# A change to a kernel

A Trainium2 kernel in raw Bass. Each change is traced through the code before it is run; then its result is given, and at the end why.

## The inputs

From the reference program:

~~~python
D_MODEL = 1024
BATCH = 1
SEQ = 1024
DEPTH = 1
CHUNK = 64
D_MIX = D_MODEL
HEAD_DIM = 64
D_A = D_MIX // 2
D_B = D_MIX - D_A
N_HEADS_A = D_A // HEAD_DIM
N_HEADS_B = D_B // HEAD_DIM
N_IDX_HEADS = 16
IDX_DIM = 64
TOPK_MAX = 256
ROPE_THETA = 500000.0
ROT_DIM = HEAD_DIM // 4
IDX_ROT_DIM = IDX_DIM // 4
RET_THETA = 10000.0
Q_BLOCK = 128
N_GROUPS = 4
EXPERTS_PER_GROUP = 8
N_EXPERTS = N_GROUPS * EXPERTS_PER_GROUP
TOP_K_FINE = 2
D_EXPERT = D_MODEL // 2
MOE_BLOCK = 128
EPS = 1e-6
SPLITS = (D_A, D_A, D_A, N_IDX_HEADS * IDX_DIM, IDX_DIM, N_IDX_HEADS, D_B, D_B, D_B, D_B)
D_IN = sum(SPLITS)
kernel_name = 'hybrid_dsa_retention_hmoe_block'
_drawn_inputs = setup_inputs
def setup_inputs(seed: int = 0) -> dict:
    key = jax.random.key(seed)
    ks = jax.random.split(key, 16)
    nrm = jax.random.normal
    D = D_MODEL
    x = nrm(ks[0], (BATCH, SEQ, D), jnp.float32)
    c = nrm(ks[1], (BATCH, D), jnp.float32)
    offs = jax.random.randint(ks[2], (BATCH, 1), 0, 4096)
    positions = (offs + jnp.arange(SEQ)[None, :]).astype(jnp.int32)
    w_ada = nrm(ks[3], (DEPTH, D, 6 * D), jnp.float32) * (0.5 * D ** -0.5)
    b_ada = 0.01 * nrm(ks[4], (DEPTH, 6 * D), jnp.float32)
    g_norm_mix = 1.0 + 0.01 * nrm(ks[5], (DEPTH, D), jnp.float32)
    w_in = nrm(ks[6], (DEPTH, D, D_IN), jnp.float32) * D ** -0.5
    w_o = nrm(ks[7], (DEPTH, D_MIX, D), jnp.float32) * D_MIX ** -0.5
    g_norm_ffn = 1.0 + 0.01 * nrm(ks[8], (DEPTH, D), jnp.float32)
    w_router_group = nrm(ks[9], (DEPTH, D, N_GROUPS), jnp.float32) * D ** -0.5
    w_router_expert = nrm(ks[10], (DEPTH, N_GROUPS, D, EXPERTS_PER_GROUP), jnp.float32) * D ** -0.5
    w_up = nrm(ks[11], (DEPTH, N_EXPERTS, D, D_EXPERT), jnp.float32) * D ** -0.5
    w_gate = nrm(ks[12], (DEPTH, N_EXPERTS, D, D_EXPERT), jnp.float32) * D ** -0.5
    w_down = nrm(ks[13], (DEPTH, N_EXPERTS, D_EXPERT, D), jnp.float32) * D_EXPERT ** -0.5
    g_norm_final = 1.0 + 0.01 * nrm(ks[14], (D,), jnp.float32)
    return {'x': x, 'c': c, 'positions': positions, 'w_ada': w_ada, 'b_ada': b_ada,
            'g_norm_mix': g_norm_mix, 'w_in': w_in, 'w_o': w_o, 'g_norm_ffn': g_norm_ffn,
            'w_router_group': w_router_group, 'w_router_expert': w_router_expert,
            'w_up': w_up, 'w_gate': w_gate, 'w_down': w_down, 'g_norm_final': g_norm_final}
def setup_inputs(seed=0):
    import zlib
    import numpy as np
    out = dict(_drawn_inputs(seed))
    spreads = {}
    factors = {'g_norm_mix': 3.696, 'g_norm_ffn': 3.459, 'g_norm_final': 5.791}
    for name, (base, spread) in spreads.items():
        noise = np.random.default_rng([zlib.crc32(name.encode()), seed]).standard_normal(out[name].shape)
        drawn = base * np.exp(spread * noise) if base else spread * noise
        out[name] = jnp.asarray(drawn.astype(out[name].dtype))
    for name, factor in factors.items():
        out[name] = (out[name] * factor).astype(out[name].dtype)
    return out
~~~

## The kernel

This version passes the check below. Parts that the changes do not touch are left out, as marked.

~~~python
from contextlib import ExitStack
import numpy as np
import concourse.bass as bass
from concourse import mybir
F32 = mybir.dt.float32
F32R = mybir.dt.float32r
I32 = mybir.dt.int32
ALU = mybir.AluOpType
ACT = mybir.ActivationFunctionType
X_AXIS = mybir.AxisListType.X
P = 128
D = 1024
S = 1024
T = S // P
KD = D // P
HD = 64
# ... lines 17 to 21 left out
NE = NG * EPG
FE = 512
KF = FE // P
EPS = 1e-6
D_IN = 4688
MAX_ITEMS = 2 * S // P + NE
HALF = KD * FE // 2
TBL = MAX_ITEMS + 2
# ... lines 30 to 32 left out
B_SPEND = (6.0, 5.0, 6.0)
MIX_SPEND = 5.0
HEADS_SPEND = (2.4, 3.2, 0, 0, 0, 0, 0, 0)
# ... lines 36 to 41 stand in the diff
PI_LO = float(np.float32(TWO_PI - PI_HI - PI_MID))
PI_IN = 3.1415925
CHUNKS_A = (("qi0", 1536, 512), ("qi1", 2048, 512), ("kiwi", 2560, 80), ("qa", 0, 512),
# ... lines 45 to 51 left out
def constant_table():
    p = np.arange(P)
    parts = {}
    parts["ident"] = np.eye(P)
    parts["before"] = (p[:, None] < p[None, :])
    parts["causal"] = (p[None, :] >= p[:, None])
    inv_a = np.float32(500000.0) ** (-np.arange(8, dtype=np.float32) / np.float32(8))
    inv_b = np.float32(10000.0) ** (-np.arange(32, dtype=np.float32) / np.float32(32))
    parts["invf"] = np.tile(np.concatenate([inv_a, inv_b])[None], (P, 1))
    lg = np.log1p(-np.exp2(-5.0 - np.arange(HB)))
    parts["kfac"] = np.exp(-(p[:, None] + 1.0) * lg[None]) * HD ** -0.5
    parts["xi"] = np.exp((p[:, None] + 1.0) * lg[None])
    parts["carry"] = np.tile(np.repeat(np.exp(P * lg), HD)[None], (P, 1))
    parts["unseen"] = np.tile(np.where(p < HD, 1.0, 0.0)[:, None], (1, HD))
# ... lines 66 to 72 stand in the diff
        off += a.shape[1]
    return np.ascontiguousarray(np.concatenate([np.asarray(a, np.float32) for a in parts.values()], 1)), at
CONST, CONST_AT = constant_table()
class Own:
    def __init__(self, engine, step):
        self.engine, self.step, self.count = engine, step, {}
        self.last = None
    def go(self, instruction, sem=None):
        sem = sem or self.step
        instruction.then_inc(sem, 1)
        self.count[sem.name] = self.count.get(sem.name, 0) + 1
        self.last = (sem, self.count[sem.name])
    def wait(self):
        self.engine.wait_ge(*self.last)
    def __call__(self, instruction, sem=None):
        self.go(instruction, sem)
        self.wait()
def block_kernel(nc, x, ccol, pos, w_ada, b_cols, b_gt1, b_sc2, b_sh2, b_gt2, g_cols, g_ffn, g_final, w_in, w_o, w_router,
                 w_up, w_gate, w_down, const, out):
    ctx = ExitStack()
    with ctx:
        def sb(name, shape, dt=F32):
            return ctx.enter_context(nc.sbuf_tensor(name, shape, dt))
        def sem(name):
            return ctx.enter_context(nc.semaphore(name))
        def sems(name, n):
            return [sem(f"{name}{i}") for i in range(n)]
        q_dram = nc.dram_tensor("q_dram", (P, 4, S), F32).ap()
# ... lines 101 to 107 stand in the diff
        BIG = sb_before("BIG", [P, 24576])
        hT = BIG[:, 0:8192].rearrange("p (k s) -> p k s", k=KD)
        ring = [BIG[:, 8192 + 4096 * i:8192 + 4096 * (i + 1)].rearrange("p (k c) -> p k c", k=KD) for i in range(2)]
        qiT = BIG[:, 16384:24576].rearrange("p (j s) -> p j s", j=8)
        ada_slot = [BIG[:, 8192:16384].rearrange("p (k c) -> p k c", k=KD),
                    BIG[:, 16384:24576].rearrange("p (k c) -> p k c", k=KD)]
        ada_late = [BIG[:, a:a + 4096].rearrange("p (k c) -> p k c", k=KD) for a in (0, 4096, 20480)]
        wb = [ring[0], ring[1],
              BIG[:, 16384:20480].rearrange("p (k c) -> p k c", k=KD),
              BIG[:, 20480:24576].rearrange("p (k c) -> p k c", k=KD)]
        wo = BIG[:, 8192:16384].rearrange("p (k c) -> p k c", k=KD)
# ... lines 119 to 125 left out
        raw = sb("raw", [P, 6, HALF])
        whi = sb("whi", [P, 4, HALF], F32R)
        wlo = sb("wlo", [P, 4, HALF], F32R)
        gt2 = sb("gt2", [P, D])[:, :]
        hhi = sb("hhi", [P, KF, P], F32R)
        hlo = sb("hlo", [P, KF, P], F32R)
        sb("spare", [P, 4096])
        xhi = sb("xhi", [P, 2, KD, P], F32R)
        xlo = sb("xlo", [P, 2, KD, P], F32R)
        sb("spare2", [P, ACC_ALL - 4096])
        cst = sb("cst", [P, CONST.shape[1]])
        ones = sb("ones", [P, P])
        WK = sb("WK", [P, 10000])
        late_sum = [BIG[:, a:a + 512] for a in (17408, 17920)] + [WK[:, 512 * m:512 * m + 512] for m in range(4)]
        def c(name):
            a, b = CONST_AT[name]
            return cst[:, a:b]
        ident = c("ident")
        cc = sb("cc", [P, KD])
        bc = sb("bc", [P, 2, KD])
        gc = sb("gc", [P, KD])
        mod = sb("mod", [P, 2, KD])
        posi = sb("posi", [P, T], I32)
# ... lines 149 to 155 stand in the diff
        cosT, sinT, nsinT = tab[:, 0], tab[:, 1], tab[:, 2]
        def work(spec):
            out_, off = {}, 0
            for name, shape in spec:
                n = int(np.prod(shape))
                v = WK[:, off:off + n]
                if len(shape) == 2:
                    v = v.rearrange("p (a b) -> p a b", a=shape[0])
                elif len(shape) == 3:
                    v = v.rearrange("p (a b c) -> p a b c", a=shape[0], b=shape[1])
                out_[name] = v
                off += n
            assert off <= 10000, off
            return out_
        W0 = work([("sq", (D,)), ("mac", (2, D)), ("dg", (512,)), ("ang", (T, 40)), ("k", (T, 40)), ("r", (T, 40)), ("c", (T, 40))])
        WA = work([("tmp", (3, 512)), ("s1", (128,)), ("s2", (128,)), ("trq", (2, 512)), ("R", (3, 1024))])
        WB = work([("qA", (2, 512)), ("kA", (2, 512)), ("qB", (512,)), ("kB", (512,)), ("v", (2, 512)),
                   ("g", (2, 512)), ("qBD", (4, 2, P)), ("kT", (4, P)), ("st", (4, P)),
                   ("y", (2, 512)), ("sq", (512,))])
        WB["S"] = KV[:, 8192:9216].rearrange("p (h n) -> p h n", h=HB)
        Wk = KV[:, 9216:10240]
        m8 = sb("m8", [P, 8])[:, :]
        WC = work([("sums", (4, 512)), ("S", (3, 1024)), ("PT", (2, 512)),
                   ("y", (512,)), ("yb", (512,)), ("yT", (8, P)), ("bias01", (256,)), ("wr", (8 * 36,)),
                   ("sq", (D,))])
# ... lines 181 to 186 left out
        WC["h2T"] = WC["yT"]
        WR = work([("e1", (T, NE)), ("e2", (T, NE)), ("A", (T, NE)), ("pre", (T, NE)), ("V", (T, NE)),
                   ("tmp", (T, NE)), ("f", (T, 8)), ("f2", (T, 8)), ("o1", (T, 8)), ("o2", (T, 8)),
# ... lines 190 to 209 stand in the diff
        f_ms = [small[:, 55 + s:56 + s] for s in range(2)]
        f_rs = [small[:, 57 + s:58 + s] for s in range(2)]
        PS = ctx.enter_context(nc.psum_tensor("PS", [P, 8, 512], F32))
# ... lines 213 to 219 left out
        G = Signals()
# ... lines 221 to 232 left out
        LATE = (("gt1", 2), ("sc2", 4), ("sh2", 3), ("gt2", 5))
        LATE_SLOT = (0, 1, 2, 0, 2, 0, 2, 0)
# ... lines 235 to 237 left out
        def tile(t):
            return slice(P * t, P * (t + 1))
# ... lines 240 to 268 left out
        TAIL = 2
        GATE, DOWN, UP = (0, 1), (2, 3), (4, 5)
        def place(i, s, q):
            if s == TAIL:
                return 6 * i + (q - 4), q
            if isinstance(i, int) and i == 0:
                return (q, q) if q in GATE else (q - 2, q - 2)
            return 6 * i + (q - 2), (2 + 6 * s + q) % 4
        def known(i, below):
            return isinstance(i, int) and i < below
        PEELED = 3
        MOST_ROUNDS = (MAX_ITEMS - PEELED - 1) // 2
# ... lines 281 to 287 left out
        def count(rounds):
            return 2 * rounds + PEELED + 1
        block = ctx.enter_context(nc.Block())
        @block.sync
        def _(sp):
# ... lines 293 to 295 left out
            for t in range(T):
                sp.dma_start(xall[:, t, :], x_v[t]).then_inc(G(f"ld_x{t}"), 16)
            for s, part in enumerate((1, 0)):
                for h in range(2):
                    sp.dma_start(ada_slot[s][:, 4 * h:4 * h + 4], wada_v[:, part, 4 * h:4 * h + 4])\
                        .then_inc(G(f"slot{2 * s + h}"), 16)
# ... lines 302 to 336 left out
            for i in range(T):
# ... lines 338 to 340 left out
                if i >= 1:
                    sp.wait_ge(G("c_ytr"), i)
                sp.dma_start(WC["yb"], yb_dram[tile(i), :]).then_inc(G("ld_yb"), 16)
                if i >= 1:
                    sp.wait_ge(G("c_x1"), i)
                    sp.dma_start(x1_dram[tile(i - 1), :], WC["x"]).then_inc(G("st_x1"), 16)
# ... lines 347 to 350 left out
                    sp.dma_start(xn_dram[tile(i - 1), :], WC["sq"]).then_inc(G("st_xn"), 16)
                    sp.wait_ge(G("st_x1"), 16 * i)
# ... lines 353 to 358 left out
            sp.dma_start(gt2, b_gt2).then_inc(G("ld_gt2"), 16)
            sp.wait_ge(G("c_x1"), T)
            sp.dma_start(x1_dram[tile(T - 1), :], WC["x"]).then_inc(G("st_x1"), 16)
            sp.wait_ge(G("c_xn"), T)
            sp.dma_start(xn_dram[tile(T - 1), :], WC["sq"]).then_inc(G("st_xn"), 16)
            sp.wait_ge(G("st_x1"), 16 * T)
            sp.wait_ge(G("r_items"), 1)
            sp.wait_ge(G("b7_ready"), len(uses7))
            rounds = nc.sync.value_load(items[0:1, 63:64], min_val=1, max_val=MOST_ROUNDS)
            def half(item, i, s, q):
                expert = nc.sync.value_load(items[0:1, item:item + 1] if isinstance(item, int) else
                                            items[0:1, bass.ds(item, 1)], min_val=0, max_val=NE - 1)
                src = (wg_v, wd_v, wu_v)[q // 2][bass.ds(expert, 1)].squeeze(0)
                h = q % 2
                if q in DOWN:
# ... lines 374 to 376 left out
                if not known(i, 1) and not (known(i, 2) and q in DOWN):
                    sp.wait_ge(G("m_lo"), place(i - 1, 0, q)[0] + 1)
                sp.dma_start(dst, src).then_inc(G(f"ld_e{q}"), 16)
            def step(i, s, last):
                for q in GATE:
                    half(i, i, s, q)
                if not known(i, 1):
                    for q in DOWN:
                        half(i - 1, i, s, q)
                for q in UP:
                    half(i, i, s, q)
# ... lines 388 to 416 stand in the diff
            own(tt(small[:, 8:16], small[:, 0:8], expo[:, :], ALU.pow), G("pool_rstd"))
            for t in range(T):
# ... lines 419 to 425 left out
            def b_root(t):
                pool.wait_ge(G("b_ms"), t + 1)
                own(tt(small[:, 40:48], small[:, 32:40], expo[:, :], ALU.pow), G("b_rs"))
            for t in range(T):
# ... lines 430 to 435 left out
                own(tt(k3, k3, c("kfac").unsqueeze(2).to_broadcast([P, HB, HD]), ALU.mult), G("b_kr"))
                if t >= 1:
                    b_root(t - 1)
            def load_late(m):
                n, h = divmod(m, 2)
                slot = LATE_SLOT[m]
                if slot in LATE_SLOT[:m]:
                    pool.wait_ge(G("late_sum"), max(k for k in range(m) if LATE_SLOT[k] == slot) + 1)
                pool.dma_start(ada_late[slot], wada_v[:, LATE[n][1], :, 512 * h:512 * h + 512])\
                    .then_inc(G(f"ld_late{slot}"), 16)
# ... lines 446 to 453 left out
            for kind, n in order:
                for m in {("late", 0): (3, 4), ("mix", 0): (5,), ("late", 1): (6,), ("late", 2): (7,)}.get((kind, n), ()):
                    load_late(m)
# ... lines 457 to 475 stand in the diff
                    if not known(i, 1):
                        pool.wait_ge(G("m_xtr"), i)
# ... lines 478 to 503 stand in the diff
            own = Own(act, G("act_step"))
            A = nc.scalar.activation
            for t in range(T):
                act.wait_ge(G(f"ld_x{t}"), 16)
                own(A(W0["sq"], xall[:, t, :], ACT.Square, accum_out=small[:, 16 + t:17 + t]), G("act_sq"))
# ... lines 509 to 511 left out
            own.go(A(flat(sinT), flat(W0["r"]), ACT.Sin))
            own.go(A(flat(nsinT), flat(W0["r"]), ACT.Sin, scale=-1.0))
            own(A(flat(cosT), flat(W0["c"]), ACT.Sin), G("rope_tab"))
            for t in range(T):
                act.wait_ge(G("xt_ready"), t + 1)
# ... lines 517 to 529 stand in the diff
                act.wait_ge(G("a_proj"), u + 1)
                if name == "va":
# ... lines 532 to 536 left out
                        act.wait_ge(G("a_tr"), m - 2)
                    dst = WA["tmp"][:, m % 3, 0:w]
# ... lines 539 to 546 stand in the diff
                act.wait_ge(G("sc_ready"), u + 1)
                if u >= 3:
                    act.wait_ge(G("sc_acc"), u - 2)
                own.go(A(WA["R"][:, u % 3, 0:K], PS[:, b:b + 2, :].rearrange("p b c -> p (b c)")[:, 0:K], ACT.Relu),
# ... lines 551 to 553 left out
            def b_evacuate(t):
# ... lines 555 to 558 left out
                own.go(A(WB["qBD"][0:64, :, 0, :], pq[0:64], ACT.Copy))
                own.go(A(WB["qBD"][64:128, :, 1, :], pq[64:128], ACT.Copy), G("b_qbd"))
                act.wait_ge(G("b_trk"), t + 1)
                own.go(A(WB["kT"], PS[:, 5, :].rearrange("p (j n) -> p j n", j=4), ACT.Copy), G("b_kT"))
            act.wait_ge(G("sc_acc"), NU)
            for t in range(T):
# ... lines 565 to 568 left out
                own.go(A(WB["v"][:, t % 2], PS[:, 2, :], ACT.Copy), G("b_v"))
                act.wait_ge(G("b_proj"), 4 * t + 4)
                own.go(A(WB["g"][:, t % 2], PS[:, 3, :], ACT.Silu), G("b_g"))
# ... lines 572 to 575 left out
            for kind, i in order:
                if kind == "heads":
                    i, lo, hi = i
                    K = cols_of(i)
                    for h in range(lo, hi + 1):
                        u = HA * i + h
                        if h < hi:
                            act.wait_ge(G("c_soft"), u + 1)
                            S_ = WC["S"][:, u % 3, 0:K]
                            own.go(A(S_, S_, ACT.Exp, bias=nmax[:, u % 4:u % 4 + 1], scale=-1.0,
                                     accum_out=ssum[:, i % 2, h:h + 1]), G("c_exp"))
                        if h > lo:
                            for g in range(groups(i)):
# ... lines 589 to 593 left out
                                own.go(A(WC["PT"][:, n % 2, 0:w], PS[:, 4 + n % 2, 0:w], ACT.Copy), G("c_pt"))
                if kind == "mix":
                    act.wait_ge(G("c_ytr"), i + 1)
                    own.go(A(WC["yT"], PS[:, 4:6, :].rearrange("p b (k n) -> p (b k) n", k=4), ACT.Copy), G("c_yT"))
                if kind == "norm":
# ... lines 599 to 602 left out
                    own.go(A(WC["sq"], WC["x"], ACT.Square, accum_out=small[:, 52:53]), G("c_sq"))
                if kind == "route":
                    act.wait_ge(G("c_htr"), i + 1)
                    own.go(A(WC["h2T"], PS[:, 4:6, :].rearrange("p b (k n) -> p (b k) n", k=4), ACT.Copy), G("c_h2"))
            act.wait_ge(G("r_arg"), 1)
            own.go(A(flat(WR["cg"]), flat(WR["cg"]), ACT.Exp))
            own(A(WR["e2x"], WR["e2x"], ACT.Exp), G("r_exp"))
            act.wait_ge(G("r_done"), 1)
            rounds = nc.scalar.value_load(items[0:1, 63:64], min_val=1, max_val=MOST_ROUNDS)
            def high(i, s, q):
                n, slot = place(i, s, q)
                act.wait_ge(G(f"ld_e{q}"), 16 * i + 16 if q not in DOWN else 16 * i)
                if not (isinstance(n, int) and n < 4):
                    act.wait_ge(G("m_used"), n - 3)
                nc.scalar.activation(whi[:, slot], raw[:, q], ACT.Copy).then_inc(G("m_hi"), 1)
            def high_rows(i, s):
# ... lines 619 to 633 stand in the diff
                    .then_inc(G("m_hhi"), 1)
            def step(i, s, last):
                if not known(i, 1):
                    high_hidden(i - 1)
                high(i, s, UP[0])
                act.wait_ge(G("m_used"), place(i, s, GATE[1])[0] + 1)
                if not known(i, 1):
                    act.wait_ge(G("m_h"), i)
                nc.scalar.activation(WM["hs"], PS[:, 2, :], ACT.Silu).then_inc(G("m_silu"), 1)
                high(i, s, UP[1])
# ... lines 644 to 655 stand in the diff
            for q in GATE:
# ... lines 657 to 678 stand in the diff
            V = nc.vector
            def own_columns(bank, scratch, at, h, signal):
                s3 = scratch.rearrange("p (k n) -> p k n", k=4)
                own(V.tensor_tensor(s3, PS[:, bank, :].rearrange("p (k n) -> p k n", k=4),
                                    ident.unsqueeze(1).to_broadcast([P, 4, P]), ALU.mult), signal)
# ... lines 684 to 688 left out
            own(V.tensor_tensor(W0["ang"], posf[:, :].unsqueeze(2).to_broadcast([P, T, 40]),
                                c("invf").unsqueeze(1).to_broadcast([P, T, 40]), ALU.mult))
# ... lines 691 to 700 left out
            own(V.tensor_scalar(small[:, 0:8], small[:, 16:24], 1.0 / D, EPS, ALU.mult, ALU.add), G("dve_ms"))
            dve.wait_ge(G("pool_rstd"), 1)
            for t in range(T):
                own.go(V.tensor_scalar(xall[:, t, :], xall[:, t, :], small[:, 8 + t:9 + t], None, ALU.mult),
                       G("xn_ready"))
            for n in range(2 * KD):
                s, k = divmod(n, KD)
                mac = W0["mac"][:, s]
                if n % 4 == 0:
                    dve.wait_ge(G(f"slot{n // 4}"), 16)
# ... lines 711 to 779 left out
            own.wait()
# ... lines 781 to 806 left out
            def late_sums(parts):
                for m in parts:
                    slot = LATE_SLOT[m]
                    w_, total = ada_late[slot], late_sum[m % 6]
                    dve.wait_ge(G(f"ld_late{slot}"), 16 * LATE_SLOT[:m + 1].count(slot))
# ... lines 812 to 843 left out
            own.wait()
# ... lines 845 to 868 left out
                    own.go(V.tensor_tensor(WB["S"][:, 4 * half:4 * half + 4],
                                           PS[:, 6 + half, :].rearrange("p (h n) -> p h n", h=4),
                                           c("causal").unsqueeze(1).to_broadcast([P, 4, P]), ALU.mult),
                           G("b_sm") if half else None)
# ... lines 873 to 913 left out
            def negated_logits(u):
# ... lines 915 to 922 left out
                own.go(V.tensor_tensor_reduce(
                    out=WC["S"][:, u % 3, 0:K], in0=PS[:, b:b + 2, :].rearrange("p b c -> p (b c)")[:, 0:K],
                    in1=bias, scale=-HD ** -0.5, scalar=3.0e38, op0=ALU.add, op1=ALU.min,
                    accum_out=nmax[:, u % 4:u % 4 + 1]), G("c_soft"))
            negated_logits(0)
            negated_logits(1)
            for kind, i in order:
# ... lines 930 to 939 left out
                if kind == "late":
                    row = LATE[i][0]
# ... lines 942 to 953 left out
                if kind == "rows":
# ... lines 955 to 957 left out
                    if i >= 1:
                        dve.wait_ge(G("c_ytr"), i)
# ... lines 960 to 972 left out
                        own(V.tensor_tensor(WC["sq"][:, part], PS[:, 7, :], WC["gt1"][:, part], ALU.mult),
                            G("b7_free"))
# ... lines 975 to 981 left out
                    own(V.scalar_tensor_tensor(WC["sq"], WC["x"], small[:, 49:50], WC["sc2"], ALU.mult, ALU.mult))
                    own(V.tensor_tensor(WC["sq"], WC["sq"], WC["sh2"], ALU.add), G("c_xn"))
# ... lines 984 to 986 left out
            dve.wait_ge(G("st_x1"), 16 * T)
# ... lines 988 to 1014 left out
            for e, o in (("e1", "o1"), ("e2", "o2")):
                own(V.tensor_tensor(WR[e].rearrange("p t (g e) -> p t g e", g=NG),
                                    WR["G"].unsqueeze(3).to_broadcast([P, T, NG, EPG]),
                                    WR[o].unsqueeze(2).to_broadcast([P, T, NG, EPG]), ALU.mult))
            own(V.tensor_tensor(WR["A"], WR["e1"], WR["e2"], ALU.add))
            own(V.memset(WR["pre"][:, 0], 0.0))
            for t in range(1, T):
                own(V.tensor_tensor(WR["pre"][:, t], WR["pre"][:, t - 1], WR["A"][:, t - 1], ALU.add))
            own(V.tensor_tensor(WR["cnt"], WR["pre"][:, T - 1], WR["A"][:, T - 1], ALU.add), G("r_dve"))
# ... lines 1024 to 1028 left out
            for k in range(1, T):
                own(V.scalar_tensor_tensor(nb, WR["cnt"], float(P * k), nb, ALU.is_gt, ALU.add))
            own(V.tensor_copy(ends[:, 0], nb))
            for n, step in enumerate((1, 2, 4, 8, 16)):
# ... lines 1033 to 1036 left out
            it2 = WR["it"][0:1, 0:MAX_ITEMS * NE].rearrange("p (i e) -> p i e", i=MAX_ITEMS)
            own(V.tensor_tensor(it2, end[0:1].unsqueeze(1).to_broadcast([1, MAX_ITEMS, NE]),
                                c("iota")[0:1, 0:MAX_ITEMS].unsqueeze(2).to_broadcast([1, MAX_ITEMS, NE]),
                                ALU.is_le))
            own(V.tensor_reduce(WR["ef"][0:1, 0:MAX_ITEMS], it2, X_AXIS, ALU.add))
            own(V.tensor_scalar(WR["ef"][0:1, 0:MAX_ITEMS], WR["ef"][0:1, 0:MAX_ITEMS], float(NE - 1), None,
                                ALU.min))
            own(V.tensor_scalar(WR["h"][0:1, 0:MAX_ITEMS // 2], c("even")[0:1, :], end[0:1, NE - 1:NE], None,
                                ALU.is_lt))
            own(V.tensor_reduce(WR["h"][0:1, 32:33], WR["h"][0:1, 0:MAX_ITEMS // 2], X_AXIS, ALU.add))
            own(V.tensor_scalar(WR["h"][0:1, 32:33], WR["h"][0:1, 32:33], (PEELED + 1) / 2, None, ALU.subtract))
            own(V.tensor_copy(items[0:1, 0:MAX_ITEMS], WR["ef"][0:1, 0:MAX_ITEMS]))
            own(V.tensor_copy(items[0:1, 63:64], WR["h"][0:1, 32:33]), G("r_items"))
            own(V.tensor_tensor(WR["start"], end, nb, ALU.subtract))
            own(V.scalar_tensor_tensor(WR["V"], WR["start"].unsqueeze(1).to_broadcast([P, T, NE]), float(P), rank,
                                       ALU.mult, ALU.add))
# ... lines 1053 to 1059 stand in the diff
            it3 = WR["it"][:, 0:768].rearrange("p (r k) -> p r k", r=16)
            own(V.tensor_scalar(WR["h48"], c("iota")[:, 1:49], float(P), None, ALU.mult))
            own(V.tensor_tensor(it3, row16.unsqueeze(2).to_broadcast([P, 16, 48]),
# ... lines 1063 to 1078 stand in the diff
                dve.wait_ge(G("m_hi"), n + 1)
                V.tensor_tensor(wlo[:, slot], raw[:, q], whi[:, slot].bitcast(F32), ALU.subtract)\
                    .then_inc(G("m_lo"), 1)
            def low_rows(i, s):
                dve.wait_ge(G("m_xhi"), i + 1)
                V.tensor_tensor(xlo[:, s], PS[:, 0:2, :].rearrange("p b (k n) -> p (b k) n", k=4),
                                xhi[:, s].bitcast(F32), ALU.subtract).then_inc(G("m_xlo"), 1)
            def low_hidden(i):
# ... lines 1087 to 1096 stand in the diff
                low(i, s, UP[0])
                low(i, s, UP[1])
                if not last:
# ... lines 1100 to 1111 stand in the diff
            for q in GATE:
# ... lines 1113 to 1138 stand in the diff
            mm, tr = nc.tensor.matmul, nc.tensor.transpose
            def turn_rows(rows, bank):
                for k in range(KD):
                    last = tr(PS[:, bank + k // 4, P * (k % 4):P * (k % 4) + P], rows[:, P * k:P * k + P], ident)
# ... lines 1143 to 1150 left out
            for s in range(2):
                pe.wait_ge(G("mac_done"), s + 1)
                for h in range(2):
                    last = mm(PS[:, 2 * s + h, :], ones[:, :], W0["mac"][:, s, 512 * h:512 * h + 512], start=True,
# ... lines 1155 to 1281 left out
            for kind, i in order:
# ... lines 1283 to 1304 left out
                if kind == "late":
                    for h in range(2):
                        pe.wait_ge(G("late_sum"), 2 * i + h + 1)
                        bank7(("late", i, h))
                        mm(PS[:, 7, :], ones[:, :], late_sum[(2 * i + h) % 6], start=True, stop=True)\
                            .then_inc(G("b7_ready"), 1)
                if kind == "mix":
# ... lines 1312 to 1317 left out
                    last.then_inc(G("c_ytr"), 1)
                    pe.wait_ge(G("c_yT"), i + 1)
                    pe.wait_ge(G("ld_wo"), 16)
                    for h in range(2):
                        bank7(("mix", i, h))
                        for k in range(KD):
                            last = mm(PS[:, 7, :], WC["yT"][:, k, :], wo[:, k, 512 * h:512 * h + 512], start=(k == 0),
                                      stop=(k == KD - 1))
                        last.then_inc(G("b7_ready"), 1)
                if kind == "route":
                    pe.wait_ge(G("c_xn"), i + 1)
                    turn_rows(WC["sq"], 4).then_inc(G("c_htr"), 1)
# ... lines 1330 to 1332 left out
                    for k in range(KD):
                        last = mm(PS[:, 7, 0:36], WC["h2T"][:, k, :], WC["wr"][:, 36 * k:36 * k + 36],
                                  start=(k == 0), stop=(k == KD - 1))
                    last.then_inc(G("b7_ready"), 1)
            pe.wait_ge(G("r_dve"), 1)
            rank = PS[:, 0, 0:256]
            mm(rank, c("before"), WR["A"].rearrange("p t e -> p (t e)"), start=True, stop=False)
# ... lines 1340 to 1348 stand in the diff
                pe.wait_ge(G(f"ld_rows{s}"), 8 * (i - s) + 16)
                if not known(i, 1):
                    pe.wait_ge(G("m_xlo"), i)
                spread = WM["Xg"][:, s].rearrange("p (n k) -> p k n", k=KD)
                for k in range(KD):
                    last = tr(PS[:, k // 4, P * (k % 4):P * (k % 4) + P], spread[:, k], ident)
                last.then_inc(G("m_xtr"), 1)
            def split_product(out_, x_hi, x_lo, w_hi, w_lo, first, final):
                mm(out_, x_hi, w_hi, start=first, stop=False)
                mm(out_, x_hi, w_lo, start=False, stop=False)
                return mm(out_, x_lo, w_hi, start=False, stop=final)
            def rows_half(i, s, q, bank):
                n, slot = place(i, s, q)
                pe.wait_ge(G("m_lo"), n + 1)
                h = q % 2
                for k in range(4):
                    part = slice(512 * k, 512 * k + 512)
                    last = split_product(PS[:, bank, :], xhi[:, s, 4 * h + k], xlo[:, s, 4 * h + k],
                                         whi[:, slot, part], wlo[:, slot, part], h == 0 and k == 0, h == 1 and k == 3)
                last.then_inc(G("m_used"), 1)
            def turn_hidden(i):
                pe.wait_ge(G("m_h"), i + 1)
                spread = WM["h"].rearrange("p (n k) -> p k n", k=KF)
                for k in range(KF):
                    last = tr(PS[:, 4, P * k:P * k + P], spread[:, k], ident)
                last.then_inc(G("m_htr"), 1)
# ... lines 1375 to 1381 stand in the diff
                    pe.wait_ge(G("m_lo"), n + 1)
                    for h in range(2):
                        for k in range(2):
                            part = slice(1024 * k + 512 * h, 1024 * k + 512 * h + 512)
                            kk = 2 * (q % 2) + k
                            last = split_product(PS[:, 5 + h, :], hhi[:, kk], hlo[:, kk], whi[:, slot, part],
                                                 wlo[:, slot, part], kk == 0, kk == KF - 1)
                    last.then_inc(G("m_used"), 1)
            def step(i, s, last):
                pe.wait_ge(G("m_xlo"), i + 1)
                if not known(i, 1):
                    pe.wait_ge(G("m_silu"), i)
                rows_half(i, s, GATE[0], 2)
                if not known(i, 1):
# ... lines 1396 to 1399 left out
                if not known(i, 1):
                    down(i, s)
                    pe.wait_ge(G("m_h"), i)
# ... lines 1403 to 1405 left out
            steps(pe, rounds, step)
            turn_hidden(count(rounds) - 1)
            down(count(rounds), TAIL)
_OUT = "out_dram"
def kernel(**inputs):
    import concourse.bacc as _bacc
    from concourse.bass_utils import run_bass_kernel_spmd as _run
    a = {k: np.asarray(v) for k, v in inputs.items()}
    def cols(v):
        return v.reshape(KD, P).T
    b = a["b_ada"][0].reshape(6, D)
# ... lines 1417 to 1448 left out
~~~

## The check

Each version is built for the chip and then run in the instruction-level simulator with its race detector on. The run must end, and the outputs must be finite and agree with the reference within bounds. A version can fail by a data race, a semaphore race, a deadlock, NaN or inf, wrong values, a read of memory that it has not written, or a refusal by the build. The simulator fills memory that was never written with NaN and refuses most reads of bytes that still belong to an earlier tile.

## Change 1, to the kernel above

~~~diff
--- before.py
+++ after.py
@@ -36,6 +36,7 @@
 TAKEN = -3.4e38
 NEG_LOGIT = -1.0e30
 ROUND = 12582912.0
+NO_TOKEN = 4096
 TWO_PI = 2.0 * np.pi
 PI_HI = 6.28125
 PI_MID = float(np.float32(np.round((TWO_PI - PI_HI) * 2**20) / 2**20))
@@ -66,7 +67,7 @@
     parts["desc"] = np.tile(np.arange(8, 0, -1)[None], (P, 1))
     parts["iota"] = np.tile(np.arange(P)[None], (P, 1))
     parts["even"] = np.tile(2 * np.arange(MAX_ITEMS // 2)[None], (P, 1))
-    parts["token"] = p[:, None] + P * np.arange(T)[None]
+    parts["token"] = p[:, None] + P * np.arange(T)[None] - NO_TOKEN
     at, off = {}, 0
     for name, a in parts.items():
         at[name] = (off, off + a.shape[1])
@@ -101,7 +102,6 @@
         yb_dram = nc.dram_tensor("yb_dram", (S, DMIX), F32).ap()
         x1_dram = nc.dram_tensor("x1_dram", (S, D), F32).ap()
         xn_dram = nc.dram_tensor("xn_dram", (S, D), F32).ap()
-        y_dram = nc.dram_tensor("y_dram", (MAX_ITEMS * P, D), F32).ap()
         before = ExitStack()
         def sb_before(name, shape):
             return before.enter_context(nc.sbuf_tensor(name, shape, F32))
@@ -149,7 +149,6 @@
         posf = sb("posf", [P, T])
         tab = sb("tab", [P, 3, T, 40])
         wsc = sb("wsc", [P, T, NIH])
-        zero = sb("zero", [P, 512])
         small = sb("small", [P, 64])
         expo = sb("expo", [P, 8])
         L = sb("L", [P, T, 36])
@@ -190,20 +189,19 @@
                    ("ca", (T, 8)), ("G", (T, NG)), ("cg", (T, NG)), ("m", (T,)), ("gm", (T,)), ("t1", (T,)),
                    ("t2", (T,)), ("e2x", (T,)), ("cnt", (NE,)), ("nb", (NE,)), ("ends", (2, NE)), ("start", (NE,)),
                    ("row", (2, T)), ("q", (2, T)), ("r", (2, T)), ("h48", (48,)), ("it", (MAX_ITEMS * NE,)),
-                   ("ohp", (2, P)), ("ohi", (2, 64)), ("ef", (64,)), ("h", (64,))])
-        WM = work([("Xg", (2, D)), ("xT", (KD, P)), ("h", (FE,)), ("hs", (FE,)), ("Y", (2, D))])
-        NF = 4
+                   ("ef", (64,)), ("h", (64,))])
+        WR["ohp"] = WK[:, 6312:6312 + 16 * P].rearrange("p (r n) -> p r n", r=16)
+        WR["ohi"] = WK[:, 8360:8360 + 16 * 2 * TBL].rearrange("p (r a n) -> p r a n", r=16, a=2)
+        WM = work([("h", (FE,)), ("hs", (FE,)), ("gap", (1192,)), ("Y", (2, D)), ("Xg", (2, D))])
         raw_all = raw[:, :, :].rearrange("p q c -> p (q c)")
-        WF = {name: [raw_all[:, D * (NF * n + s):D * (NF * n + s + 1)] for s in range(NF)]
-              for n, name in enumerate(("y1", "y2"))}
-        WF["sq"] = raw_all[:, 8 * D:9 * D]
-        WF["x"] = [WK[:, 6144 + D * s:6144 + D * (s + 1)] for s in range(2)] + \
-            [raw_all[:, D * s:D * (s + 1)] for s in (9, 10)]
-        WF["gf"] = WK[:, 8192:8192 + D]
+        WF = {"x": [raw_all[:, D * t:D * t + D] for t in range(T)], "sq": raw_all[:, 8 * D:9 * D],
+              "gf": WK[:, 8360:8360 + D]}
         sw = sb("sw", [P, 2, T])
-        srow = sb("srow", [P, 2, T], I32)
         tbl = sb("tbl", [P, TBL], I32)
-        gidx = sb("gidx", [P, 2 * NF], I32)
+        gidx = sb("gidx", [P, 2], I32)
+        sidx = sb("sidx", [P, 2], I32)
+        tw = sb("tw", [P, TBL])
+        wcol = sb("wcol", [P, 2])
         ssum = sb("ssum", [P, 2, 8])
         nmax = sb("nmax", [P, 4])
         items = sb("items", [1, 64], I32)
@@ -388,29 +386,22 @@
                 if known(i, 1):
                     sp.wait_ge(G("r_done"), 1)
                     sp.dma_start(WF["gf"], g_final).then_inc(G("ld_gf"), 16)
-                    for t in range(2):
-                        sp.dma_start(WF["x"][t], x1_dram[tile(t), :]).then_inc(G(f"ld_x{t}"), 16)
             steps(sp, rounds, step)
             for q in DOWN:
                 half(count(rounds) - 1, count(rounds), TAIL, q)
             sp.wait_ge(G("m_end"), 1)
-            for t in range(2, NF):
+            for t in range(T):
                 sp.dma_start(WF["x"][t], x1_dram[tile(t), :]).then_inc(G(f"ld_x{t}"), 16)
             for t in range(T):
                 sp.wait_ge(G("f_out"), t + 1)
-                sp.dma_start(out[tile(t), :], WF["x"][t % NF]).then_inc(G(f"slot{t % NF}"), 16)
-                n = t - 1 + NF
-                if NF <= n < T:
-                    sp.wait_ge(G(f"slot{n % NF}"), 16 + 16 * (n // NF))
-                    sp.dma_start(WF["x"][n % NF], x1_dram[tile(n), :]).then_inc(G(f"ld_x{n}"), 16)
-            for s in range(NF):
-                sp.wait_ge(G(f"slot{s}"), 16 + 16 * (T // NF))
+                sp.dma_start(out[tile(t), :], WF["x"][t]).then_inc(G(f"slot{t % 4}"), 16)
+            for s in range(4):
+                sp.wait_ge(G(f"slot{s}"), 16 + 16 * (T // 4))
         @block.gpsimd
         def _(pool):
             own = Own(pool, G("pool_step"))
             tt = nc.gpsimd.tensor_tensor
             own.go(nc.gpsimd.memset(expo[:, :], -0.5))
-            own(nc.gpsimd.memset(zero[:, :], 0.0), G("pool_zeros"))
             own(nc.gpsimd.memset(ones[:, :], 1.0), G("pool_ones"))
             own(nc.gpsimd.memset(KV[:, 8192:10240], 0.0), G("pool_zero"))
             pool.wait_ge(G("dve_ms"), 1)
@@ -457,19 +448,35 @@
                 if kind == "norm":
                     pool.wait_ge(G("c_ms"), n + 1)
                     own(tt(small[:, 49:50], small[:, 48:49], expo[:, 0:1], ALU.pow), G("c_rs"))
+            pool.wait_ge(G("c_ytr"), T)
+            own(nc.gpsimd.memset(WM["Xg"], 0.0), G("xg_clear"))
             pool.wait_ge(G("r_done"), 1)
             pool.wait_ge(G("st_xn"), 16 * T)
+            pool.wait_ge(G("st_x1"), 16 * T)
             rounds = nc.gpsimd.value_load(items[0:1, 63:64], min_val=1, max_val=MOST_ROUNDS)
             def take_index(column, s):
                 nc.gpsimd.tensor_copy(gidx[:, s:s + 1], column).then_inc(G("m_idx"), 1)
             def gather(s):
                 nc.gpsimd.indirect_dma_start(
                     out=WM["Xg"][:, s], out_offset=None, in_=xn_dram,
-                    in_offset=bass.IndirectOffsetOnAxis(ap=gidx[:, s:s + 1], axis=0)).then_inc(G(f"ld_rows{s}"), 16)
+                    in_offset=bass.IndirectOffsetOnAxis(ap=gidx[:, s:s + 1], axis=0),
+                    bounds_check=S - 1, oob_is_err=False).then_inc(G(f"ld_rows{s}"), 16)
+            def add_rows(s):
+                nc.gpsimd.indirect_dma_start(
+                    out=x1_dram, out_offset=bass.IndirectOffsetOnAxis(ap=sidx[:, s:s + 1], axis=0),
+                    in_=WM["Y"][:, s], in_offset=None, bounds_check=S - 1, oob_is_err=False,
+                    compute_op=ALU.add).then_inc(G(f"st_y{s}"), 16)
+            def column(table, i):
+                return table[:, i:i + 1] if known(i, PEELED + 1) else table[:, bass.ds(i, 1)]
+            def take_place(i, s):
+                nc.gpsimd.tensor_copy(sidx[:, s:s + 1], column(tbl, i)).then_inc(G("m_place"), 1)
+            def take_weight(i, s):
+                nc.gpsimd.tensor_copy(wcol[:, s:s + 1], column(tw, i)).then_inc(G("m_w"), 1)
             for i in range(2):
                 take_index(tbl[:, i:i + 1], i)
             pool.wait_ge(G("m_idx"), 2)
             gather(0)
+            take_weight(0, 0)
             def step(i, s, last):
                 if not last:
                     pool.wait_ge(G("m_idx"), i + 2)
@@ -478,26 +485,25 @@
                     pool.wait_ge(G(f"ld_rows{s}"), 8 * (i - s) + 16)
                     take_index(tbl[:, i + 2:i + 3] if known(i, PEELED) else tbl[:, bass.ds(i + 2, 1)], s)
                     gather(1 - s)
+                if not known(i, 1):
+                    pool.wait_ge(G("m_place"), i)
+                    if not known(i, 2):
+                        pool.wait_ge(G(f"st_y{s}"), 8 * (i - s))
+                    pool.wait_ge(G("m_yd"), i)
+                    add_rows(1 - s)
+                take_place(i, s)
+                if not last:
+                    take_weight(i + 1, 1 - s)
             steps(pool, rounds, step)
+            pool.wait_ge(G("m_place"), count(rounds))
+            pool.wait_ge(G("st_y0"), 8 * count(rounds))
+            pool.wait_ge(G("m_yd"), count(rounds))
+            add_rows(1)
             pool.wait_ge(G("m_end"), 1)
             def f_root(t):
                 pool.wait_ge(G("f_ms"), t + 1)
                 own(tt(f_rs[t % 2], f_ms[t % 2], expo[:, 0:1], ALU.pow), G("f_rs"))
-            def gather_pair(t):
-                s = t % NF
-                if t >= NF:
-                    pool.wait_ge(G("f_sum"), t - NF + 1)
-                for e, name in enumerate(("y1", "y2")):
-                    column = gidx[:, 2 * s + e:2 * s + e + 1]
-                    own(nc.gpsimd.tensor_copy(column, srow[:, e, t:t + 1]))
-                    nc.gpsimd.indirect_dma_start(
-                        out=WF[name][s], out_offset=None, in_=y_dram,
-                        in_offset=bass.IndirectOffsetOnAxis(ap=column, axis=0)).then_inc(G(f"f_y{s}"), 16)
-            for t in range(NF - 1):
-                gather_pair(t)
-            for t in range(T):
-                if t + NF - 1 < T:
-                    gather_pair(t + NF - 1)
+            for t in range(T):
                 f_root(t)
         @block.scalar
         def _(act):
@@ -517,13 +523,6 @@
                 b = 4 + 2 * (t % 2)
                 own.go(A(hT[:, :, tile(t)], PS[:, b:b + 2, :].rearrange("p b (k n) -> p (b k) n", k=4), ACT.Copy),
                        G("hT_raw"))
-            act.wait_ge(G("pool_zeros"), 1)
-            def zero_rows(n):
-                n, h = divmod(n, 2)
-                rows = slice(n * MAX_ITEMS // 4 * P, (n + 1) * MAX_ITEMS // 4 * P)
-                act.dma_start(y_dram[rows, 512 * h:512 * h + 512].rearrange("(i p) c -> p i c", p=P),
-                              zero[:, :].unsqueeze(1).to_broadcast([P, MAX_ITEMS // 4, 512]))\
-                    .then_inc(G(f"st_y{h}"), 16)
             def a_copy(u):
                 name, _, w = CHUNKS_A[u // T]
                 t = u % T
@@ -539,8 +538,6 @@
                 own.go(A(dst, PS[:, u % 4, 0:w], ACT.Copy), G("a_copied"))
             for u in range(NA1 * T):
                 a_copy(u)
-                if T <= u < T + 8:
-                    zero_rows(u - T)
             for u in range(NU):
                 K = cols_of(FIRST_SCORED + u // NIH)
                 b = 2 * (u % 3)
@@ -619,15 +616,6 @@
                 act.wait_ge(G("m_xtr"), i + 1)
                 nc.scalar.activation(xhi[:, s], PS[:, 0:2, :].rearrange("p b (k n) -> p (b k) n", k=4), ACT.Copy)\
                     .then_inc(G("m_xhi"), 1)
-            def down_half(i, s, after):
-                act.wait_ge(G("m_used"), after + 1)
-                act.wait_ge(G(f"st_y{s}"), 8 * (i - s) + 64)
-                nc.scalar.activation(WM["Y"][:, s, 0:512], PS[:, 5, :], ACT.Copy).then_inc(G("m_ya"), 1)
-            def store(i, s):
-                act.wait_ge(G("m_ya"), i + 1)
-                act.wait_ge(G("m_yd"), i + 1)
-                rows = slice(i * P, (i + 1) * P) if known(i, PEELED) else bass.ds(i * P, P)
-                act.dma_start(y_dram[rows, :], WM["Y"][:, s]).then_inc(G(f"st_y{s}"), 16)
             def high_hidden(i):
                 act.wait_ge(G("m_htr"), i + 1)
                 nc.scalar.activation(hhi[:, :, :], PS[:, 4, :].rearrange("p (k n) -> p k n", k=KF), ACT.Copy)\
@@ -644,12 +632,8 @@
                 if not last:
                     high_rows(i + 1, 1 - s)
                     high(i + 1, 1 - s, GATE[0])
-                if not known(i, 1):
-                    down_half(i - 1, 1 - s, place(i, s, DOWN[1])[0])
                 if not last:
                     high(i + 1, 1 - s, GATE[1])
-                if not known(i, 1):
-                    store(i - 1, 1 - s)
                 for q in DOWN:
                     high(i + 1, TAIL if last else 1 - s, q)
             high_rows(0, 0)
@@ -657,22 +641,13 @@
                 high(0, 0, q)
             steps(act, rounds, step)
             high_hidden(count(rounds) - 1)
-            down_half(count(rounds) - 1, 1, place(count(rounds), TAIL, DOWN[1])[0])
-            store(count(rounds) - 1, 1)
-            act.wait_ge(G("m_idx"), count(rounds) + 1)
-            act.wait_ge(G("st_y0"), 8 * count(rounds) + 64)
-            act.wait_ge(G("st_y1"), 8 * count(rounds) + 64)
+            act.wait_ge(G("m_hlo"), count(rounds))
+            act.wait_ge(G("st_y0"), 8 * count(rounds))
+            act.wait_ge(G("st_y1"), 8 * count(rounds))
             own(A(small[:, 62:63], expo[:, 0:1], ACT.Copy), G("m_end"))
-            def f_scale(t):
-                act.wait_ge(G(f"f_y{t % NF}"), 32 * (t // NF + 1))
-                y1 = WF["y1"][t % NF]
-                own(A(y1, y1, ACT.Copy, scale=sw[:, 0, t:t + 1]), G("f_scaled"))
-            f_scale(0)
-            for t in range(T):
-                if t < T - 1:
-                    f_scale(t + 1)
-                act.wait_ge(G("f_sum"), t + 1)
-                own(A(WF["sq"], WF["x"][t % NF], ACT.Square, accum_out=small[:, 53 + t % 2:54 + t % 2]), G("f_sq"))
+            for t in range(T):
+                act.wait_ge(G(f"ld_x{t}"), 32)
+                own(A(WF["sq"], WF["x"][t], ACT.Square, accum_out=small[:, 53 + t % 2:54 + t % 2]), G("f_sq"))
         @block.vector
         def _(dve):
             own = Own(dve, G("dve_step"))
@@ -1053,7 +1028,6 @@
             for e, name in enumerate(("e1", "e2")):
                 own(V.tensor_tensor(WR["tmp"], WR[name], WR["V"], ALU.mult))
                 own(V.tensor_reduce(WR["row"][:, e], WR["tmp"], X_AXIS, ALU.add))
-                own(V.tensor_copy(srow[:, e, :], WR["row"][:, e]))
             row16 = WR["row"].rearrange("p e t -> p (e t)")
             q16 = WR["q"].rearrange("p e t -> p (e t)")
             r16 = WR["r"].rearrange("p e t -> p (e t)")
@@ -1063,16 +1037,25 @@
                                 WR["h48"].unsqueeze(1).to_broadcast([P, 16, 48]), ALU.is_ge))
             own(V.tensor_reduce(q16, it3, X_AXIS, ALU.add))
             own(V.scalar_tensor_tensor(r16, q16, -float(P), row16, ALU.mult, ALU.add))
-            for n in range(2 * T):
-                e, t = divmod(n, T)
-                if n >= 2:
-                    dve.wait_ge(G("r_acc"), n - 1)
-                own.go(V.tensor_scalar(WR["ohp"][:, n % 2], c("iota"), WR["r"][:, e, t:t + 1], None, ALU.is_equal))
-                own.go(V.tensor_scalar(WR["ohi"][:, n % 2], c("iota")[:, 0:64], WR["q"][:, e, t:t + 1],
-                                       c("token")[:, t:t + 1], ALU.is_equal, ALU.mult), G("r_oh"))
+            ohp, ohi = WR["ohp"], WR["ohi"]
+            own.go(V.tensor_tensor(ohi[:, :, 1], c("iota")[:, 0:TBL].unsqueeze(1).to_broadcast([P, 16, TBL]),
+                                   q16.unsqueeze(2).to_broadcast([P, 16, TBL]), ALU.is_equal))
             own.wait()
-            dve.wait_ge(G("r_acc"), 2 * T)
-            own(V.tensor_copy(tbl[:, :], PS[:, 2, 0:TBL]), G("r_done"))
+            for e in range(2):
+                own.go(V.tensor_tensor(ohi[:, 8 * e:8 * e + 8, 0], ohi[:, 8 * e:8 * e + 8, 1],
+                                       c("token").unsqueeze(2).to_broadcast([P, T, TBL]), ALU.mult))
+            own.go(V.tensor_tensor(ohp[:, 0:8], c("iota").unsqueeze(1).to_broadcast([P, 8, P]),
+                                   r16[:, 0:8].unsqueeze(2).to_broadcast([P, 8, P]), ALU.is_equal))
+            own.wait()
+            for e in range(2):
+                own.go(V.tensor_tensor(ohi[:, 8 * e:8 * e + 8, 1], ohi[:, 8 * e:8 * e + 8, 1],
+                                       sw[:, e, :].unsqueeze(2).to_broadcast([P, T, TBL]), ALU.mult),
+                       G("r_oh") if e == 0 else None)
+            own.go(V.tensor_tensor(ohp[:, 8:16], c("iota").unsqueeze(1).to_broadcast([P, 8, P]),
+                                   r16[:, 8:16].unsqueeze(2).to_broadcast([P, 8, P]), ALU.is_equal), G("r_oh"))
+            dve.wait_ge(G("r_acc"), 1)
+            own(V.tensor_copy(tw[:, :], PS[:, 2, TBL:2 * TBL]))
+            own(V.tensor_scalar(tbl[:, :], PS[:, 2, 0:TBL], float(NO_TOKEN), None, ALU.add), G("r_done"))
             rounds = nc.vector.value_load(items[0:1, 63:64], min_val=1, max_val=MOST_ROUNDS)
             def low(i, s, q):
                 n, slot = place(i, s, q)
@@ -1087,10 +1070,12 @@
                 dve.wait_ge(G("m_hhi"), i + 1)
                 V.tensor_tensor(hlo[:, :, :], PS[:, 4, :].rearrange("p (k n) -> p k n", k=KF),
                                 hhi[:, :, :].bitcast(F32), ALU.subtract).then_inc(G("m_hlo"), 1)
-            def down_half(i, s, after):
+            def down_rows(i, s, after):
                 dve.wait_ge(G("m_used"), after + 1)
-                dve.wait_ge(G(f"st_y{s}"), 8 * (i - s) + 64)
-                V.tensor_copy(WM["Y"][:, s, 512:1024], PS[:, 6, :]).then_inc(G("m_yd"), 1)
+                if not known(i, 2):
+                    dve.wait_ge(G(f"st_y{s}"), 8 * (i - s))
+                V.tensor_tensor(WM["Y"][:, s], PS[:, 5:7, :].rearrange("p b c -> p (b c)"), gt2, ALU.mult)\
+                    .then_inc(G("m_yd"), 1)
             def step(i, s, last):
                 if not known(i, 1):
                     low_hidden(i - 1)
@@ -1100,12 +1085,14 @@
                     low(i + 1, 1 - s, GATE[0])
                     low_rows(i + 1, 1 - s)
                 if not known(i, 1):
-                    down_half(i - 1, 1 - s, place(i, s, DOWN[1])[0])
+                    down_rows(i - 1, 1 - s, place(i, s, DOWN[1])[0])
                 if not last:
                     low(i + 1, 1 - s, GATE[1])
                 dve.wait_ge(G("m_silu"), i + 1)
                 dve.wait_ge(G("m_used"), place(i, s, UP[1])[0] + 1)
-                V.tensor_tensor(WM["h"], WM["hs"], PS[:, 3, :], ALU.mult).then_inc(G("m_h"), 1)
+                dve.wait_ge(G("m_w"), i + 1)
+                V.scalar_tensor_tensor(WM["h"], WM["hs"], wcol[:, s:s + 1], PS[:, 3, :], ALU.mult, ALU.mult)\
+                    .then_inc(G("m_h"), 1)
                 for q in DOWN:
                     low(i + 1, TAIL if last else 1 - s, q)
             low_rows(0, 0)
@@ -1113,26 +1100,19 @@
                 low(0, 0, q)
             steps(dve, rounds, step)
             low_hidden(count(rounds) - 1)
-            down_half(count(rounds) - 1, 1, place(count(rounds), TAIL, DOWN[1])[0])
+            down_rows(count(rounds) - 1, 1, place(count(rounds), TAIL, DOWN[1])[0])
             dve.wait_ge(G("m_end"), 1)
             dve.wait_ge(G("ld_gf"), 16)
             def f_finish(t):
-                xf = WF["x"][t % NF]
+                xf = WF["x"][t]
                 dve.wait_ge(G("f_rs"), t + 1)
                 own(V.scalar_tensor_tensor(xf, xf, f_rs[t % 2], WF["gf"], ALU.mult, ALU.mult), G("f_out"))
             for t in range(T):
                 s = t % 2
-                xf, y1, y2 = WF["x"][t % NF], WF["y1"][t % NF], WF["y2"][t % NF]
-                dve.wait_ge(G(f"f_y{t % NF}"), 32 * (t // NF + 1))
-                dve.wait_ge(G("f_scaled"), t + 1)
-                own(V.scalar_tensor_tensor(y1, y2, sw[:, 1, t:t + 1], y1, ALU.mult, ALU.add))
-                own(V.tensor_tensor(y1, y1, gt2, ALU.mult))
-                dve.wait_ge(G(f"ld_x{t}"), 32)
-                own(V.tensor_tensor(xf, xf, y1, ALU.add), G("f_sum"))
+                dve.wait_ge(G("f_sq"), t + 1)
+                own(V.tensor_scalar(f_ms[s], small[:, 53 + s:54 + s], 1.0 / D, EPS, ALU.mult, ALU.add), G("f_ms"))
                 if t >= 1:
                     f_finish(t - 1)
-                dve.wait_ge(G("f_sq"), t + 1)
-                own(V.tensor_scalar(f_ms[s], small[:, 53 + s:54 + s], 1.0 / D, EPS, ALU.mult, ALU.add), G("f_ms"))
             f_finish(T - 1)
         @block.tensor
         def _(pe):
@@ -1340,9 +1320,11 @@
             mm(rank, ones[:, :], WR["pre"].rearrange("p t e -> p (t e)"), start=False, stop=True)
             mm(PS[:, 1, 0:NE], ones[:, :], WR["cnt"], start=True, stop=True).then_inc(G("r_pe"), 1)
             for n in range(2 * T):
-                pe.wait_ge(G("r_oh"), n + 1)
-                mm(PS[:, 2, 0:64], WR["ohp"][:, n % 2], WR["ohi"][:, n % 2], start=(n == 0),
-                   stop=(n == 2 * T - 1)).then_inc(G("r_acc"), 1)
+                if n % T == 0:
+                    pe.wait_ge(G("r_oh"), n // T + 1)
+                last = mm(PS[:, 2, 0:2 * TBL], WR["ohp"][:, n], WR["ohi"][:, n].rearrange("p a n -> p (a n)"),
+                          start=(n == 0), stop=(n == 2 * T - 1))
+            last.then_inc(G("r_acc"), 1)
             pe.wait_ge(G("r_done"), 1)
             rounds = nc.tensor.value_load(items[0:1, 63:64], min_val=1, max_val=MOST_ROUNDS)
             def turn(i, s):
@@ -1375,7 +1357,6 @@
             def down(i, s):
                 pe.wait_ge(G("m_hlo"), i)
                 if not known(i, 2):
-                    pe.wait_ge(G("m_ya"), i - 1)
                     pe.wait_ge(G("m_yd"), i - 1)
                 for q in DOWN:
                     n, slot = place(i, s, q)
~~~

### Trace

1. Hunks in the diff's order.
- `NO_TOKEN = 4096`; `parts["token"]` is shifted by -4096.
- `y_dram` and `zero` go.
- `WR["ohp"]` moves to WK 6312..8360 and `WR["ohi"]` to 8360..9960. WM becomes h, hs, gap, Y, Xg. WF keeps eight x tiles in raw, and gf sits at WK 8360. `sidx`, `tw`, `wcol` are new; `srow` goes.
- SP: early x loads go, and all eight x1 loads follow `m_end`; stores use `slot{t % 4}`.
- Pool: `xg_clear` memset, wait on `st_x1`, bounded gather, `add_rows`, `take_place`, `take_weight`; `gather_pair` goes.
- ACT: `zero_rows`, `down_half`, `store` and `f_scale` go; there are new waits before `m_end`, and the f loop waits on `ld_x` only.
- DVE: one-hots are built in bulk, with `tw` and `tbl`; `down_rows` reads banks 5 and 6; h is weighted; the f loop is reordered.
- PE: 16 table matmuls write `PS[:, 2, 0:100]` with one `r_acc`; the `m_ya` wait goes.

2. Layout. MAX_ITEMS is 48 and TBL is 50. WR sums to 1536 + 256 + 64 + 32 + 32 + 40 + 32 + 32 + 64 + 32 + 48 + 48 + 1536 + 128 = 3880, below ohp at 6312. ohi takes 16·100 = 1600 and ends at 9960, within 10000. WM gives h 0, hs 512, gap 1024, Y 2216, Xg 4264..6312. raw holds 12288 columns and WF uses 9216. The views fit.

3. Does the Xg memset hit live WC bytes? WC has S at 2048..5120, PT to 6144, y to 6656. `pool.wait_ge(G("c_ytr"), T)` follows PE's last turn of y, after all heads have been consumed. The placing of `WC["x"]` is left out, so nothing is claimed for it. WC itself fills 9760 of 10000, which leaves no room for a 1024-wide x inside `work`.

4. Does DVE write ohi (8360..9960) while the last `xn_dram` store still reads `WC["sq"]` (8736..9760)? The printed DVE wait is on `st_x1`, and lines 988 to 1014 are left out. The old SP load of gf at 8192..9216 also overlapped sq and printed only an `r_done` wait before it. DMAs on one queue are not ordered by completion, as the Trainium skill's DMA page says. An unseen `st_xn` wait may feed `r_items` or `r_done`. The lines between q16 and `r_done` show none, so it would come earlier. This stays a small unseen risk.

5. Table build. q equality goes to `ohi[:, :, 1]` and `own.wait()` follows. The token product goes to half 0, ohp 0..7 is built, and another wait follows. Half 1 is then multiplied by sw for e=0, with `r_oh` 1. For e=1 the product increments the step semaphore, and ohp 8..15 then gives `r_oh` 2, behind it on the same strict FIFO with a DRAIN between. PE waits 1 at n=0 and 2 at n=8. The sum is token-4096 or 0, and adding 4096 yields the token or 4096. The weight column is sw or 0. 100 fp32 columns fit one bank. `r_acc` 1 comes from the last matmul. The `tw` copy is waited on before `tbl` signals `r_done`. This part is sound.

6. Padding rows. Index 4096 exceeds `bounds_check=S - 1`, so the gather leaves Xg at zero or at an older finite row. Weight 0 makes h zero, and the scatter skips the row. The two choices of one token have different experts, so one scatter repeats no valid index.

7. Are the accumulates ordered? At i=1 Pool waits `m_place` 1 and `m_yd` 1, then adds item 0 on st_y0. At i=2, s=0, it waits st_y0 at 16 before adding item 1. At i=3, s=1, it waits st_y1 at 16 before item 2. At the end, with C=count, it waits st_y0 at 8C, which is C/2 adds, then adds item C-1. Every add waits for the previous one. The skill's DMA page requires that for accumulates over the same bytes. The x1 stores are covered by `st_x1` at 16·T.

8. sidx and wcol reuse. `take_place(i, s)` overwrites the index of item i-2, whose add was waited on by st_y{s}. `take_weight(i + 1, 1 - s)` overwrites item i-1's weight after `m_yd` i, and DVE issued h(i-1) before that down_rows. DVE waits `m_w` i+1 before reading. Both close.

9. Y and banks 5, 6. `down_rows(i-1, 1-s)` waits the add of item i-3 on that slot: for item 2, 8·2 = 16 on st_y0. PE's `down` waits `m_yd` i-1, and DVE alone now reads both banks, so dropping `m_ya` loses nothing. Each new DVE operation has at most one PSUM input.

10. Circular waits? Pool issues gather(i+1) in step i before waiting `m_yd` i. DVE needs that gather through xtr, xhi and low_rows before `down_rows`. The item i weight was issued in Pool step i-1. No cycle appears.

11. Final phase entry. ACT waits st_y0 and st_y1 at 8C, which implies all `m_yd` and the DVE lows on raw. ACT's own reads are earlier in its queue. SP then loads raw, and each ld_x reaches 32. The gf load follows `r_done`, after PE consumed ohi. Slot semaphores end at 48 each. All of this is ordered.

12. Final statistics. ACT runs `act.wait_ge(G(f"ld_x{t}"), 32)` and then writes `accum_out=small[:, 53 + t % 2:54 + t % 2]`. DVE waits `f_sq` t+1 and reads `small[:, 53 + s:54 + s]`. What keeps ACT at t=2 from overwriting column 53 before DVE has read it for t=0? The old ACT waited `f_sum` t+1, and DVE issued that sum after the f_ms read of t-1. That wait went with `f_sum`. In the new loop ACT waits for the load and for itself only, and SP issues all eight loads together after `m_end`.

13. A path by way of another engine? SP's x loads do not depend on `f_out`, and Pool signals only `f_rs`, which ACT never waits on. Between DVE's read at t and ACT's write at t+2 there is thus no edge, for t = 0 to 5. At t=1 DVE also passes through `f_finish(0)`, waiting on Pool's pow and a 1024-wide operation, while ACT runs on. A late DVE read would take a later tile's sum.

14. The neighbours hold. f_ms[s] is rewritten at t after `f_finish(t-2)` waited `f_rs` t-1. f_rs is rewritten after f_ms t+1, behind that finish. The in-place x write follows `f_sq`.

15. Weighing. The routed-expert rewrite traces clean on the printed lines, with the sq overlap of step 4 unseen. The missing ACT wait on DVE over small columns 53 and 54 is an unordered write after read on every schedule, and the race detector should report it in the final phase. Wrong values could follow, but the race is met first.

Verdict before the run: it fails with a data race (chance of passing: 7 in 100).

### Result

The version failed with a data race.

~~~text
RaceCondition: Single-core race (core 0)
WRITE(small) without proper synchronization with prior op READ(small) which is DVE instruction #1631, but this WRITE is only synchronized with DVE instructions through #1630.
Prior Instruction I-5507 : DVE TensorScalarPtr wait:S[f_sq]>=1 out=[dt.float32@small_set+55:[[64, 128], [1, 1]]] in=[dt.float32@small_set+53:[[64, 128], [1, 1]], 0.0009765625, 0.000001] op0=AluOpType.mult reverse0=False op1=AluOpType.add reverse1=False apply_transpose=False is_tensor_scalar_addr=False is_scalar_tensor_tensor=False is_tensor_tensor_scan=False negate_second_output=False  update:S[f_ms]++1
Current Instruction I-2540 : ACT Activation wait:S[ld_x2]>=32 out=[dt.float32@raw_set+8192:[[12288, 128], [1, 1024]], dt.float32@small_set+53:[[64, 128], [1, 1]]] in=[dt.float32@raw_set+2048:[[12288, 128], [1, 1024]], 0, 1, 0] func=ActivationFunctionType.Square  update:S[f_sq]++1
~~~

## Trying a fix

Step 12 found it: ACT's Square behind `ld_x2` writes `small` column 53 over DVE #1631's `f_ms` read for t=0, while ACT is ordered only through #1630. The repair supplies that edge for both columns: from t=2, ACT waits for `f_ms` t-1.

~~~diff
--- before.py
+++ after.py
@@ -648,4 +648,6 @@
             for t in range(T):
                 act.wait_ge(G(f"ld_x{t}"), 32)
+                if t >= 2:
+                    act.wait_ge(G("f_ms"), t - 1)
                 own(A(WF["sq"], WF["x"][t], ACT.Square, accum_out=small[:, 53 + t % 2:54 + t % 2]), G("f_sq"))
         @block.vector
~~~

Count t-1 of `f_ms` is signalled by the DVE read at t-2, the last reader of the column that ACT rewrites at t. That read needs only `f_sq` t-1 and older `f_rs` values, so no circular wait arises. Later increments follow the counted ones on DVE. No space is added. The remaining risk is a fault hidden behind this one, in the later stores or in the values of the reworked expert path. Chance of passing: 86 in 100.

The patched version passed the check.

The patched version passed, so the run confirms the missing edge and shows no further fault under the check; it was not run on a chip. The patch cures the fault: the `f_ms` read of tile t-2 now precedes ACT's write at t. It gives up ACT running further ahead, down to two tiles, and no part of the change. A separate, otherwise unused sum column for each tile, on both engines, would need no such wait.

## Why change 1 failed

The rule comes from the message: a write must be ordered after the last read of the same bytes on another engine. In the kernel before the change, `act.wait_ge(G("f_sum"), t + 1)` protected the two columns, because DVE issued that sum after the `f_ms` read of t-1.

A chip is exposed too: the Trainium skill's overview calls unsynchronized access to one memory by independent engines a real hazard. If DVE falls about two tiles behind, a row is scaled by another tile's sum; whether it does is not run.

The trace in hindsight. Steps 12 and 13 decided it, and they hold: the lost `f_sum` wait, no path through SP or Pool, and conflicts for t = 0 to 5. Step 4's unseen `st_xn` wait was a guess. The patched version keeps that layout and passes, so the simulator finds the `sq` overlap ordered, as it does the `Xg` memset of step 3 with its left-out place of `WC["x"]`. The same pass supports steps 5 to 11 and 14, whose lines the patch leaves as the change wrote them. It settles nothing about the chip.

To carry over. When a change deletes a pipeline stage, list the waits on its semaphore and check every reused buffer that they guarded, `accum_out` columns included, for a remaining edge from the last reader back to the next writer.
